# A change to a kernel

A Trainium2 kernel in Tile for eight cores. Each change is traced through the code before it is run; then its result is given, and at the end why.

## The inputs

From the reference program:

~~~python
D_MODEL = 1024
BATCH = 1
SEQ = 1024
DEPTH = 2
N_MIXERS = 2
N_A_LAYERS = (DEPTH + 1) // 2
N_B_LAYERS = DEPTH // 2
HGRN_EXPAND = 128
HGRN_HEADS = D_MODEL // HGRN_EXPAND
HGRN_HEAD_K = HGRN_EXPAND
HGRN_HEAD_V = D_MODEL // HGRN_HEADS
HGRN_CHUNK = 32
CONV_WIDTH = 31
D_FF = 4 * D_MODEL
DEEPNORM_ALPHA = (2.0 * DEPTH) ** 0.25
DEEPNORM_BETA = (8.0 * DEPTH) ** -0.25
LN_EPS = 1e-5
RMS_EPS = 1e-6
GATE_EPS = 1e-6
kernel_name = "hgrn2_conformer_interleaved_deepnorm"
_drawn_inputs = setup_float32
def setup_float32(seed: int = 0) -> dict:
    key = jax.random.key(0)
    ks = jax.random.split(key, 20)
    D, F, K = D_MODEL, D_FF, CONV_WIDTH
    beta = DEEPNORM_BETA
    def nrm(k, shape, scale):
        return jax.random.normal(k, shape, jnp.float32) * scale
    x = nrm(ks[0], (BATCH, SEQ, D), 1.0)
    ln_mix_g = 1.0 + nrm(ks[1], (DEPTH, D), 0.02)
    ln_mix_b = nrm(ks[2], (DEPTH, D), 0.02)
    ln_ffn_g = 1.0 + nrm(ks[3], (DEPTH, D), 0.02)
    ln_ffn_b = nrm(ks[4], (DEPTH, D), 0.02)
    ffn_w1 = nrm(ks[5], (DEPTH, D, F), D ** -0.5 * beta)
    ffn_w2 = nrm(ks[6], (DEPTH, F, D), F ** -0.5 * beta)
    col_scale = jnp.concatenate([jnp.ones((2 * D,), jnp.float32), jnp.full((D,), beta, jnp.float32),
                                 jnp.ones((D,), jnp.float32)])
    a_w_in = nrm(ks[7], (N_A_LAYERS, D, 4 * D), D ** -0.5) * col_scale
    a_lb_logits = nrm(ks[8], (N_A_LAYERS, D), 0.5)
    a_norm_g = 1.0 + nrm(ks[9], (N_A_LAYERS, D), 0.02)
    a_w_out = nrm(ks[10], (N_A_LAYERS, D, D), D ** -0.5 * beta)
    b_w_pw1 = nrm(ks[11], (N_B_LAYERS, D, 2 * D), D ** -0.5)
    b_b_pw1 = nrm(ks[12], (N_B_LAYERS, 2 * D), 0.02)
    b_w_dw = nrm(ks[13], (N_B_LAYERS, K, D), K ** -0.5)
    b_b_dw = nrm(ks[14], (N_B_LAYERS, D), 0.02)
    b_ln_g = 1.0 + nrm(ks[15], (N_B_LAYERS, D), 0.02)
    b_ln_b = nrm(ks[16], (N_B_LAYERS, D), 0.02)
    b_w_pw2 = nrm(ks[17], (N_B_LAYERS, D, D), D ** -0.5 * beta)
    b_b_pw2 = nrm(ks[18], (N_B_LAYERS, D), 0.02)
    return {"x": x, "ln_mix_g": ln_mix_g, "ln_mix_b": ln_mix_b, "ln_ffn_g": ln_ffn_g, "ln_ffn_b": ln_ffn_b,
            "ffn_w1": ffn_w1, "ffn_w2": ffn_w2,
            "a_w_in": a_w_in, "a_lb_logits": a_lb_logits, "a_norm_g": a_norm_g, "a_w_out": a_w_out,
            "b_w_pw1": b_w_pw1, "b_b_pw1": b_b_pw1, "b_w_dw": b_w_dw, "b_b_dw": b_b_dw,
            "b_ln_g": b_ln_g, "b_ln_b": b_ln_b, "b_w_pw2": b_w_pw2, "b_b_pw2": b_b_pw2}
def setup_float32(seed=0):
    import zlib
    import numpy as np
    out = dict(_drawn_inputs(seed))
    spreads = {}
    factors = {'a_norm_g': 8.0,
     'b_b_pw1': 8.0,
     'b_b_dw': 7.133,
     'b_ln_g': 8.0,
     'b_ln_b': 8.0,
     'b_b_pw2': 4.16}
    for name, (base, spread) in spreads.items():
        noise = np.random.default_rng([zlib.crc32(name.encode()), seed]).standard_normal(out[name].shape)
        drawn = base * np.exp(spread * noise) if base else spread * noise
        out[name] = __import__('jax').numpy.asarray(drawn.astype(out[name].dtype))
    for name, factor in factors.items():
        out[name] = (out[name] * factor).astype(out[name].dtype)
    return out
def setup_inputs():
    return {k: jnp.asarray(v).astype(jnp.bfloat16) for k, v in setup_float32(0).items()}
~~~

## The kernel

This version passes the check below. Lines that stand in the diff are not repeated here, as marked.

~~~python
import math
import concourse.bass as bass
from concourse import mybir
BF = mybir.dt.bfloat16
F32 = mybir.dt.float32
AF = mybir.ActivationFunctionType
ALU = mybir.AluOpType
ET = mybir.EngineType
RG = [list(range(8))]
P = 128
KD = 8
ALPHA = math.sqrt(2.0)
IA = 1.0 / ALPHA
SQA = ALPHA ** -0.5
LN_EPS = 1e-5
LN2 = math.log(2.0)
SH = 22.0 * LN2
def input_shard_spec():
    return {}
def kernel(tc, ins, outs):
    nc = tc.nc
# ... lines 22 to 28 stand in the diff
    ):
        _body(tc, nc, pid, ins, outs, cp, ring, kp, pp)
# ... lines 31 to 38 stand in the diff
    V = nc.vector
    G = nc.gpsimd
    x = ins["x"]
# ... lines 42 to 47 stand in the diff
            out=t[:],
# ... lines 49 to 69 stand in the diff
                    pattern=[[-1, P]], channel_multiplier=1)
    m8 = mp.tile([P, 64, 8], F32, name="m8")
    G.memset(m8[:], 1.0)
    G.memset(m8[:, :, 0:1], 0.0)
# ... lines 74 to 79 stand in the diff
                    pattern=[[0, 4], [-8, 16], [0, 8]], channel_multiplier=1)
    G.affine_select(out=mM[:], in_=mM[:], compare_op=ALU.is_ge, fill=0.0, base=0,
                    pattern=[[0, 4], [8, 16], [1, 8]], channel_multiplier=-1)
    m1 = mp.tile([P, 4, 8, 2, 8], BF, name="m1")
    G.memset(m1[:], 0.0)
    m1t = mp.tile([P, 4, 8, 8], BF, name="m1t")
    G.memset(m1t[:], 1.0)
    G.affine_select(out=m1t[:], in_=m1t[:], compare_op=ALU.is_ge, fill=0.0, base=0,
                    pattern=[[0, 4], [-16, 8], [0, 8]], channel_multiplier=1)
    G.affine_select(out=m1t[:], in_=m1t[:], compare_op=ALU.is_ge, fill=0.0, base=7,
                    pattern=[[0, 4], [16, 8], [0, 8]], channel_multiplier=-1)
# ... lines 91 to 170 stand in the diff
        G.tensor_tensor(lex, l64, c[:, :, 7], op=ALU.subtract)
        G.tensor_tensor(args[:, 4, :].rearrange("p (a b) -> p a b", b=16),
                        lin[:, :, 15:16].broadcast_to([P, 4, 16]), lin[:], op=ALU.subtract)
        for li, g in enumerate((2, 4, 8)):
            a = args[:, li, :].rearrange("p (n two g) -> p n two g", two=2, g=g)
# ... lines 176 to 276 stand in the diff
            w = 8 * g
# ... lines 278 to 292 stand in the diff
            if S is not None:
                Sb[c] = mp.tile([P, P], BF, name=f"Sb{h}{c}")
                G.tensor_copy(Sb[c][:], S[:])
            Sn = mp.tile([P, P], F32, name=f"S{h}{c}")
            if S is None:
                V.tensor_copy(Sn[:], kv[:, cs])
# ... lines 299 to 348 stand in the diff
            ve = tp2.tile([P, 1], F32, name="ve")
            V.tensor_scalar(ve[:], mv[:, 1:2], eps, None, op0=ALU.add)
            G.tensor_tensor(rstd[:], ve[:], mhalf[:], op=ALU.pow)
# ... lines 352 to 486 stand in the diff
                cc.wait_inc(sem, inc, acquire=[ev[:]])
            nc.scalar.dma_start(out=out[0, :, n * 512:(n + 1) * 512].rearrange("(r p) c -> p r c", p=P), in_=ev[:])
~~~

## The check

Each version is built for the chip and then run in the instruction-level simulator with its race detector on. The run must end, and the outputs must be finite and agree with the reference within bounds. A version can fail by a data race, a semaphore race, a deadlock, NaN or inf, wrong values, a read of memory that it has not written, or a refusal by the build. The simulator fills memory that was never written with NaN and refuses most reads of bytes that still belong to an earlier tile. Tile gives a tile its slot at its first write; tiles of one tag take their slots in the order in which the code first writes them, while other ready work may be reordered; a deadlock over slots is found when the kernel is built. The race detector takes semaphore waits and drains, with what follows from them, as order. Queue order serves between TensorE's matmuls and transposes, except in the row-tile case below; on another engine it does not order a compute instruction's write after an earlier compute instruction's read, whatever the distance. It also counts as data races, when nothing orders them, two engines on one PSUM bank and 32-partition quadrant, reads included; two matmuls from different row tiles of one tiling mode into one bank and quadrant; and two Pool instructions in which different Q7 cores both read or both write the same 16 partitions, the cores being counted from each operand's start partition. A wait on an engine's compute instruction covers its earlier compute instructions. Most reads of SBUF or PSUM bytes last written under another tensor's name are refused, padding included.

## Change 1, to the kernel above

~~~diff
--- before.py
+++ after.py
@@ -22,7 +22,7 @@
     pid = nc.partition_id()
     with (
         tc.tile_pool(name="const", bufs=1) as cp,
-        tc.tile_pool(name="ring", bufs=10) as ring,
+        tc.tile_pool(name="ring", bufs=20) as ring,
         tc.tile_pool(name="keep", bufs=1) as kp,
         tc.tile_pool(name="ps", bufs=8, space=bass.MemoryType.PSUM) as pp,
         tc.manual_schedule(engines={ET.PE, ET.Activation}),
@@ -31,8 +31,8 @@
 def _body(tc, nc, pid, ins, outs, cp, ring, kp, pp):
     def bank(name):
         return pp.tile([P, 512], F32, name=name, tag="b")
-    def bank_bf(name):
-        return pp.tile([P, 8, P], BF, name=name, tag="b")
+    def bank_bf(name, n=8):
+        return pp.tile([P, n, P], BF, name=name, tag="b")
     def mm(out, lhsT, rhs, start, stop):
         nc.tensor.matmul(out, lhsT, rhs, start=start, stop=stop)
     act = nc.scalar.activation
@@ -42,6 +42,7 @@
     hp = tc.tile_pool(name="mix", bufs=1)
     mp = hp.__enter__()
     w_in = ins["a_w_in"]
+    nc.scalar.preload_act_table_set("silu_and_others")
     def load_w(idx, name):
         t = mp.tile([P, KD, P], BF, name=name)
         nc.sync.dma_start(
@@ -49,21 +50,53 @@
             in_=w_in[0, :, bass.ds(pid * P + idx * 1024, P)].rearrange("(k p) f -> p k f", p=P),
         )
         return t
-    xs = []
-    def load_x(i):
-        t = mp.tile([P, 1024], BF, name=f"xs{i}", tag="xs", bufs=5)
-        nc.sync.dma_start(out=t[:], in_=x[0, i * P:(i + 1) * P, :])
-        xs.append(t)
-    for i in range(2):
-        load_x(i)
+    xT = [mp.tile([P, KD, 512], BF, name=f"xT{h}") for h in range(2)]
+    def load_x(h):
+        for k in range(KD):
+            eng = nc.scalar if k % 2 else nc.sync
+            eng.dma_start_transpose(out=xT[h][:, k, :], in_=x[0, h * 512:(h + 1) * 512, k * P:(k + 1) * P])
+    wq = load_w(0, "wq")
+    load_x(0)
     wf = load_w(1, "wf")
-    for i in range(2, 4):
-        load_x(i)
-    wq = load_w(0, "wq")
-    for i in range(4, 8):
-        load_x(i)
     wv = load_w(2, "wv")
+    load_x(1)
     wg = load_w(3, "wg")
+    vrows = cp.tile([P, P], BF, name="vrows")
+    G.memset(vrows[:], 0.0)
+    def rows(r0, n, src):
+        nc.sync.dma_start(out=vrows[r0:r0 + n, :], in_=src)
+    rows(96, 1, ins["a_norm_g"][:, bass.ds(pid * P, P)])
+    xo = cp.tile([P, 1024], BF, name="xo")
+    nc.sync.dma_start(out=xo[:], in_=x[0, bass.ds(pid * P, P), :])
+    rows(0, 16, ins["ln_mix_g"].rearrange("l (k p) -> (l k) p", p=P))
+    rows(16, 16, ins["ln_mix_b"].rearrange("l (k p) -> (l k) p", p=P))
+    rows(32, 16, ins["ln_ffn_g"].rearrange("l (k p) -> (l k) p", p=P))
+    rows(48, 16, ins["ln_ffn_b"].rearrange("l (k p) -> (l k) p", p=P))
+    rows(64, 16, ins["b_b_pw1"].rearrange("l (k p) -> (l k) p", p=P))
+    rows(80, 8, ins["b_ln_g"].rearrange("l (k p) -> (l k) p", p=P))
+    rows(88, 8, ins["b_ln_b"].rearrange("l (k p) -> (l k) p", p=P))
+    wdn = cp.tile([31, 1024], BF, name="wdn")
+    nc.sync.dma_start(out=wdn[:], in_=ins["b_w_dw"][0, :, :])
+    bdw = cp.tile([1, 1024], BF, name="bdw")
+    nc.sync.dma_start(out=bdw[:], in_=ins["b_b_dw"][:, :])
+    bp2 = cp.tile([1, 1024], BF, name="bp2")
+    nc.sync.dma_start(out=bp2[:], in_=ins["b_b_pw2"][:, :])
+    stream = []
+    def wchunk(src, name):
+        t = ring.tile([P, 4, 512], BF, name=name, tag="w")
+        d = nc.sync.dma_start(out=t[:], in_=src.rearrange("(k p) f -> p k f", p=P))
+        if len(stream) >= 3:
+            tc.add_manual_dep(d.ins, stream[-3].ins.name,
+                              mybir.DependencyInfo(mybir.DependencyClass.Sync, mybir.DependencyReason.DATA),
+                              reason="few weight loads in flight")
+        stream.append(d)
+        return t
+    def wblock(src, rows_, cols, name):
+        return [wchunk(src[rows_ + 512 * i:rows_ + 512 * (i + 1), cols:cols + 512], f"{name}_{i}") for i in range(2)]
+    zero_r = mp.tile([P, 512], BF, name="zero_r")
+    G.memset(zero_r[:], 0.0)
+    zero_l = cp.tile([P, P], BF, name="zero_l")
+    G.memset(zero_l[:], 0.0)
     ident = cp.tile([P, P], BF, name="ident")
     G.memset(ident[:], 0.0)
     G.affine_select(out=ident[:], in_=ident[:], compare_op=ALU.not_equal, fill=1.0, base=0,
@@ -74,6 +107,13 @@
     m16 = mp.tile([P, 4, 16], F32, name="m16")
     G.memset(m16[:], 1.0)
     G.memset(m16[:, :, 0:1], 0.0)
+    def cbias(val, name):
+        t = cp.tile([P, 1], F32, name=name)
+        G.memset(t[:], val)
+        return t
+    b_rms = cbias(1e-6, "b_rms")
+    mhalf = cbias(-0.5, "mhalf")
+    b_s = cbias(-SH, "b_s")
     mM = mp.tile([P, 4, 16, 8], BF, name="mM")
     G.memset(mM[:], 2.0 ** 44)
     G.affine_select(out=mM[:], in_=mM[:], compare_op=ALU.is_ge, fill=0.0, base=0,
@@ -91,80 +131,59 @@
     G.tensor_copy(m1[:, :, :, 1, :], m1t[:])
     meanw = mp.tile([P, P], BF, name="meanw")
     G.memset(meanw[:], 1.0 / 128.0)
-    zero_l = mp.tile([P, P], BF, name="zero_l")
-    G.memset(zero_l[:], 0.0)
-    zero_r = mp.tile([P, 512], BF, name="zero_r")
-    G.memset(zero_r[:], 0.0)
     ones1 = cp.tile([1, P], BF, name="ones1")
     G.memset(ones1[:], 1.0)
-    def cbias(val, name):
-        t = cp.tile([P, 1], F32, name=name)
-        G.memset(t[:], val)
-        return t
-    b_lnh = cbias(-LN2, "b_lnh")
-    b_rms = cbias(1e-6, "b_rms")
-    mhalf = cbias(-0.5, "mhalf")
-    b_q = cbias(-LN2 - SH, "b_q")
-    b_k = cbias(-SH, "b_k")
-    vrows = cp.tile([P, P], BF, name="vrows")
-    G.memset(vrows[:], 0.0)
-    def rows(r0, n, src):
-        nc.gpsimd.dma_start(out=vrows[r0:r0 + n, :], in_=src)
-    rows(0, 16, ins["ln_mix_g"].rearrange("l (k p) -> (l k) p", p=P))
-    rows(16, 16, ins["ln_mix_b"].rearrange("l (k p) -> (l k) p", p=P))
-    rows(32, 16, ins["ln_ffn_g"].rearrange("l (k p) -> (l k) p", p=P))
-    rows(48, 16, ins["ln_ffn_b"].rearrange("l (k p) -> (l k) p", p=P))
-    rows(64, 16, ins["b_b_pw1"].rearrange("l (k p) -> (l k) p", p=P))
-    rows(80, 8, ins["b_ln_g"].rearrange("l (k p) -> (l k) p", p=P))
-    rows(88, 8, ins["b_ln_b"].rearrange("l (k p) -> (l k) p", p=P))
-    rows(96, 1, ins["a_norm_g"][:, bass.ds(pid * P, P)])
-    wdn = cp.tile([31, 1024], BF, name="wdn")
-    nc.gpsimd.dma_start(out=wdn[:], in_=ins["b_w_dw"][0, :, :])
-    bdw = cp.tile([1, 1024], BF, name="bdw")
-    nc.gpsimd.dma_start(out=bdw[:], in_=ins["b_b_dw"][:, :])
-    bp2 = cp.tile([1, 1024], BF, name="bp2")
-    nc.gpsimd.dma_start(out=bp2[:], in_=ins["b_b_pw2"][:, :])
-    xo = cp.tile([P, 1024], BF, name="xo")
-    nc.gpsimd.dma_start(out=xo[:], in_=x[0, bass.ds(pid * P, P), :])
-    xT = mp.tile([P, KD, 1024], BF, name="xT")
-    def transposes(i):
-        pt = bank_bf(f"pt{i}")
-        for k in range(KD):
-            nc.tensor.transpose(pt[:, k, :], xs[i][:, k * P:(k + 1) * P], ident[:])
-        dst = xT[:, :, i * P:(i + 1) * P]
-        if i % 3 == 2:
-            nc.scalar.copy(dst, pt[:])
-        else:
-            V.tensor_copy(dst, pt[:])
-    def proj(w, h, name):
-        ps = bank(name)
-        for k in range(KD):
-            mm(ps[:], w[:, k, :], xT[:, k, h * 512:(h + 1) * 512], k == 0, k == KD - 1)
-        return ps
+    identA = cp.tile([P, P], BF, name="identA")
+    G.tensor_scalar(identA[:], ident[:], ALPHA, None, op0=ALU.mult)
+    id32 = cp.tile([P, 32], BF, name="id32")
+    G.memset(id32[:], 0.0)
+    for r in range(4):
+        G.tensor_copy(id32[32 * r:32 * r + 32, :], ident[32 * r:32 * r + 32, 32 * r:32 * r + 32])
+    def warm(n, rhs=None):
+        wb = bank("warm")
+        for i in range(n):
+            mm(wb[:], zero_l[:], rhs, True, True)
     def t_(name, shape=(P, 512), dt=BF, h=0):
         return mp.tile(list(shape), dt, name=f"{name}{h}")
-    qps, EA, EB, EMq, EMk, kk, Pm, Dc = {}, {}, {}, {}, {}, {}, {}, {}
-    def fgate(h, fps):
-        e = mp.tile([P, 512], F32, name=f"e{h}", tag="f32", bufs=10)
+    def f32t(name, h, shape=(P, 512)):
+        return mp.tile(list(shape), F32, name=f"{name}{h}", tag="f32", bufs=9)
+    def proj(pairs, h):
+        pss = [bank(n + str(h)) for _, n in pairs]
+        for k in range(KD):
+            for (w, n), ps in zip(pairs, pss):
+                mm(ps[:], w[:, k, :], xT[h][:, k, :], k == 0, k == KD - 1)
+        return pss
+    def proj_v(h):
+        vps = bank(f"vps{h}")
+        for c in range(4):
+            for k in range(KD):
+                mm(vps[:, c * P:(c + 1) * P], xT[h][:, k, c * P:(c + 1) * P], wv[:, k, :], k == 0, k == KD - 1)
+        return vps
+    EA, EB, EMq, EMk, kk, Pm, Dc, lin_ = {}, {}, {}, {}, {}, {}, {}, {}
+    sq, gs, Vb = {}, {}, {}
+    def fgate(h, fps, mid=None):
+        e = f32t("e", h)
         act(e[:], fps[:], AF.Exp, scale=-1.0)
-        u = mp.tile([P, 512], F32, name=f"u{h}", tag="f32", bufs=10)
+        u = f32t("u", h)
         V.tensor_scalar(u[:], e[:], 1.0, 1.0e6, op0=ALU.add, op1=ALU.min)
-        lm = mp.tile([P, 512], F32, name=f"lm{h}", tag="f32", bufs=10)
+        lm = f32t("lm", h)
         act(lm[:], u[:], AF.Ln)
-        ff = mp.tile([P, 512], F32, name=f"ff{h}", tag="f32", bufs=10)
+        ff = f32t("ff", h)
         act(ff[:], lm[:], AF.Exp, scale=-1.0)
+        if mid is not None:
+            mid()
+        c = f32t("c", h, (P, 64, 8))
+        c2 = c[:].rearrange("p a b -> p (a b)")
+        V.tensor_tensor_scan(c2, m8[:].rearrange("p a b -> p (a b)"), lm[:], 0.0, ALU.mult, ALU.add)
+        dM = f32t("dM", h, (P, 64, 8))
+        V.tensor_tensor(dM[:], c[:], c[:, :, 3:4].broadcast_to([P, 64, 8]), op=ALU.subtract)
         kk[h] = t_("kk", h=h)
         V.tensor_scalar(kk[h][:], ff[:], -1.0, 1.0, op0=ALU.mult, op1=ALU.add)
-        c = mp.tile([P, 64, 8], F32, name=f"c{h}", tag="f32", bufs=10)
-        c2 = c[:].rearrange("p a b -> p (a b)")
-        V.tensor_tensor_scan(c2, m8[:].rearrange("p a b -> p (a b)"), lm[:], 0.0, ALU.mult, ALU.add)
-        dM = mp.tile([P, 64, 8], F32, name=f"dM{h}", tag="f32", bufs=10)
-        V.tensor_tensor(dM[:], c[:], c[:, :, 3:4].broadcast_to([P, 64, 8]), op=ALU.subtract)
-        dB = mp.tile([P, 64, 8], F32, name=f"dB{h}", tag="f32", bufs=10)
-        G.tensor_tensor(dB[:], c[:], c[:, :, 7:8].broadcast_to([P, 64, 8]), op=ALU.subtract)
         lin = mp.tile([P, 4, 16], F32, name=f"lin{h}")
         V.tensor_tensor_scan(lin[:].rearrange("p a b -> p (a b)"), m16[:].rearrange("p a b -> p (a b)"),
                              c[:, :, 7], 0.0, ALU.mult, ALU.add)
+        dB = f32t("dB", h, (P, 64, 8))
+        G.tensor_tensor(dB[:], c[:], c[:, :, 7:8].broadcast_to([P, 64, 8]), op=ALU.subtract)
         args = mp.tile([P, 5, 64], F32, name=f"args{h}")
         l64 = lin[:].rearrange("p a b -> p (a b)")
         lex = args[:, 3, :]
@@ -176,101 +195,67 @@
             lx = lex.rearrange("p (n two g) -> p n two g", two=2, g=g)
             ln_ = l64.rearrange("p (n two g) -> p n two g", two=2, g=g)
             n = 64 // (2 * g)
-            mid = lx[:, :, 1, 0:1].broadcast_to([P, n, g])
-            G.tensor_tensor(a[:, :, 0, :], mid, ln_[:, :, 0, :], op=ALU.subtract)
-            G.tensor_tensor(a[:, :, 1, :], lx[:, :, 1, :], mid, op=ALU.subtract)
+            mid_ = lx[:, :, 1, 0:1].broadcast_to([P, n, g])
+            G.tensor_tensor(a[:, :, 0, :], mid_, ln_[:, :, 0, :], op=ALU.subtract)
+            G.tensor_tensor(a[:, :, 1, :], lx[:, :, 1, :], mid_, op=ALU.subtract)
         EA[h], EB[h], EMq[h], EMk[h] = (t_(n, h=h) for n in ("EA", "EB", "EMq", "EMk"))
         dMf = dM[:].rearrange("p a b -> p (a b)")
         dBf = dB[:].rearrange("p a b -> p (a b)")
-        act(EA[h][:], c2, AF.Exp, scale=-1.0, bias=b_lnh[:])
-        act(EMq[h][:], dMf, AF.Exp, scale=-1.0, bias=b_q[:])
-        act(EMk[h][:], dMf, AF.Exp, bias=b_k[:])
+        act(EA[h][:], c2, AF.Exp, scale=-1.0)
+        act(EMk[h][:], dMf, AF.Exp, bias=b_s[:])
+        act(EMq[h][:], dMf, AF.Exp, scale=-1.0, bias=b_s[:])
         act(EB[h][:], dBf, AF.Exp)
         Pm[h] = mp.tile([P, 5, 64], BF, name=f"Pm{h}")
         act(Pm[h][:], args[:], AF.Exp, scale=-1.0)
         Dc[h] = mp.tile([P, 4], F32, name=f"Dc{h}")
         act(Dc[h][:], lin[:, :, 15], AF.Exp, scale=-1.0)
-    for h in range(2):
-        for i in range(4 * h, 4 * h + 4):
-            transposes(i)
-        fps = proj(wf, h, f"fps{h}")
-        qps[h] = proj(wq, h, f"qps{h}")
-        fgate(h, fps)
-    Vb = {}
-    for h in range(2):
-        vps = bank(f"vps{h}")
-        for c in range(4):
-            tok = (4 * h + c) * P
-            for k in range(KD):
-                mm(vps[:, c * P:(c + 1) * P], xT[:, k, tok:tok + P], wv[:, k, :], k == 0, k == KD - 1)
-        Vb[h] = t_("V", h=h)
-        nc.scalar.copy(Vb[h][:], vps[:])
-    sq = {}
-    for h in range(2):
-        th = mp.tile([P, 512], F32, name=f"th{h}", tag="f32", bufs=10)
-        act(th[:], qps[h][:], AF.Tanh, scale=0.5)
-        sq[h] = t_("sq", h=h)
-        V.scalar_tensor_tensor(sq[h][:], th[:], 1.0, qps[h][:], op0=ALU.add, op1=ALU.mult)
-    gs = {}
-    for h in range(2):
-        gps = proj(wg, h, f"gps{h}")
-        tg = mp.tile([P, 512], F32, name=f"tg{h}", tag="f32", bufs=10)
-        act(tg[:], gps[:], AF.Tanh, scale=0.5)
-        gs[h] = mp.tile([P, 512], F32, name=f"gs{h}", tag="f32", bufs=10)
-        V.scalar_tensor_tensor(gs[h][:], tg[:], 1.0, gps[:], op0=ALU.add, op1=ALU.mult)
-    vps_ = bank_bf("vecps")
-    nc.tensor.transpose(vps_[:, 0, 0:97], vrows[0:97, :], ident[0:97, 0:97])
-    vec = cp.tile([P, 97], F32, name="vec")
-    V.tensor_copy(vec[:], vps_[:, 0, 0:97])
-    wps_ = bank_bf("wdps")
-    for k in range(KD):
-        nc.tensor.transpose(wps_[:, k, 0:31], wdn[:, k * P:(k + 1) * P], ident[0:31, 0:31])
-    wd = cp.tile([P, KD, 31], BF, name="wd")
-    V.tensor_copy(wd[:], wps_[:, :, 0:31])
-    ngh = cp.tile([P, 1], F32, name="ngh")
-    V.tensor_scalar(ngh[:], vec[:, 96:97], 0.5 * IA, None, op0=ALU.mult)
-    bp2s = bp2
-    V.tensor_scalar(bp2s[:], bp2[:], IA, None, op0=ALU.mult)
-    send = kp.tile([P, 8, P], BF, name="send")
-    S = None
-    for h in range(2):
-        qA, kB, qM, kM = (t_(n, h=h) for n in ("qA", "kB", "qM", "kM"))
-        V.tensor_tensor(kB[:], kk[h][:], EB[h][:], op=ALU.mult)
-        V.tensor_tensor(kM[:], kk[h][:], EMk[h][:], op=ALU.mult)
-        v8 = lambda ap: ap.rearrange("p (a b) -> p a b", b=8)
-        kE = t_("kE", h=h)
-        V.tensor_tensor(v8(kE[:]), v8(kB[:]), Pm[h][:, 4, :].unsqueeze(2).broadcast_to([P, 64, 8]), op=ALU.mult)
-        V.tensor_tensor(qA[:], sq[h][:], EA[h][:], op=ALU.mult)
-        V.tensor_tensor(qM[:], sq[h][:], EMq[h][:], op=ALU.mult)
-        lev = {}
+    qA, qM, kB, kM, kE, qI, lev = {}, {}, {}, {}, {}, {}, {}
+    v8 = lambda ap: ap.rearrange("p (a b) -> p a b", b=8)
+    def levels(h, s, src, engs):
         for li, g in enumerate((2, 4, 8)):
-            lev[g] = t_(f"lev{g}_", h=h)
+            if (h, g) not in lev:
+                lev[h, g] = t_(f"lev{g}_", h=h)
             n = 64 // (2 * g)
             r = lambda ap: ap.rearrange("p (n two g w) -> p n two g w", two=2, g=g, w=8)
             pr = Pm[h][:, li, :].rearrange("p (n two g) -> p n two g", two=2, g=g)
-            for s, src in ((0, kB), (1, qA)):
-                eng = G if (s + li) % 2 else V
-                eng.tensor_tensor(r(lev[g][:])[:, :, s], r(src[:])[:, :, s],
-                                  pr[:, :, s, :].unsqueeze(3).broadcast_to([P, n, g, 8]), op=ALU.mult)
-        qI = t_("qI", h=h)
-        V.tensor_tensor(v8(qI[:]), v8(qA[:]), Pm[h][:, 3, :].unsqueeze(2).broadcast_to([P, 64, 8]), op=ALU.mult)
-        kps = bank_bf(f"kps{h}")
-        for c in range(4):
-            nc.tensor.transpose(kps[:, c, :], kE[:, c * P:(c + 1) * P], ident[:])
-        kET = t_("kET", (P, 4, P), h=h)
-        nc.scalar.copy(kET[:], kps[:, 0:4, :])
+            engs[li].tensor_tensor(r(lev[h, g][:])[:, :, s], r(src[:])[:, :, s],
+                                   pr[:, :, s, :].unsqueeze(3).broadcast_to([P, n, g, 8]), op=ALU.mult)
+    def kside(h):
+        kB[h], kM[h], kE[h] = (t_(n, h=h) for n in ("kB", "kM", "kE"))
+        V.tensor_tensor(kM[h][:], kk[h][:], EMk[h][:], op=ALU.mult)
+        V.tensor_tensor(kB[h][:], kk[h][:], EB[h][:], op=ALU.mult)
+        V.tensor_tensor(v8(kE[h][:]), v8(kB[h][:]), Pm[h][:, 4, :].unsqueeze(2).broadcast_to([P, 64, 8]), op=ALU.mult)
+        levels(h, 0, kB[h], (G, V, G))
+    def qside(h):
+        qA[h], qM[h], qI[h] = (t_(n, h=h) for n in ("qA", "qM", "qI"))
+        V.tensor_tensor(qM[h][:], sq[h][:], EMq[h][:], op=ALU.mult)
+        V.tensor_tensor(qA[h][:], sq[h][:], EA[h][:], op=ALU.mult)
+        levels(h, 1, qA[h], (V, G, V))
+        G.tensor_tensor(v8(qI[h][:]), v8(qA[h][:]), Pm[h][:, 3, :].unsqueeze(2).broadcast_to([P, 64, 8]), op=ALU.mult)
+    kET, sA, sB, sC, ops_ = {}, {}, {}, {}, {}
+    send = kp.tile([P, 8, P], BF, name="send")
+    st_ = [None]
+    pM_, p1_, po_, kv_ = {}, {}, {}, {}
+    def rec_k(h):
+        kps = bank_bf(f"kps{h}", 4)
+        for c in range(4):
+            nc.tensor.transpose(kps[:, c, :], kE[h][:, c * P:(c + 1) * P], ident[:])
+        kET[h] = t_("kET", (P, 4, P), h=h)
+        nc.scalar.copy(kET[h][:], kps[:])
+    def rec_diag(h):
         pM = bank(f"pM{h}")
         for c in range(4):
             cs = slice(c * P, (c + 1) * P)
-            mm(pM[:, cs], kM[:, cs], qM[:, cs], True, True)
-        sA = t_("sA", h=h)
-        V.tensor_tensor(sA[:], pM[:], mM[:].rearrange("p a b c -> p (a b c)"), op=ALU.mult)
+            mm(pM[:, cs], kM[h][:, cs], qM[h][:, cs], True, True)
+        sA[h] = t_("sA", h=h)
+        V.tensor_tensor(sA[h][:], pM[:], mM[:].rearrange("p a b c -> p (a b c)"), op=ALU.mult)
         p1 = bank(f"p1{h}")
         for c in range(4):
             cs = slice(c * P, (c + 1) * P)
-            mm(p1[:, cs], kB[:, cs], qA[:, cs], True, True)
-        sB = t_("sB", h=h)
-        V.tensor_tensor(sB[:], p1[:], m1[:].rearrange("p a b c d -> p (a b c d)"), op=ALU.mult)
+            mm(p1[:, cs], kB[h][:, cs], qA[h][:, cs], True, True)
+        sB[h] = t_("sB", h=h)
+        V.tensor_tensor(sB[h][:], p1[:], m1[:].rearrange("p a b c d -> p (a b c d)"), op=ALU.mult)
+    def rec_lev(h):
         po = bank(f"po{h}")
         mm(po[:], zero_l[:], zero_r[:], True, False)
         for g in (8, 4, 2):
@@ -278,15 +263,17 @@
             for c in range(4):
                 for j in range(P // (2 * w)):
                     b = c * P + j * 2 * w
-                    mm(po[2 * w * j:2 * w * j + w, b + w:b + 2 * w], lev[g][:, b:b + w],
-                       lev[g][:, b + w:b + 2 * w], False, False)
+                    mm(po[2 * w * j:2 * w * j + w, b + w:b + 2 * w], lev[h, g][:, b:b + w],
+                       lev[h, g][:, b + w:b + 2 * w], False, False)
         mm(po[:], zero_l[:], zero_r[:], False, True)
-        sC = t_("sC", h=h)
-        nc.scalar.copy(sC[:], po[:])
+        sC[h] = t_("sC", h=h)
+        nc.scalar.copy(sC[h][:], po[:])
+    def rec_out(h):
         kv = bank(f"kv{h}")
         for c in range(4):
             cs = slice(c * P, (c + 1) * P)
-            mm(kv[:, cs], kET[:, c, :], Vb[h][:, cs], True, True)
+            mm(kv[:, cs], kET[h][:, c, :], Vb[h][:, cs], True, True)
+        S = st_[0]
         Sb = {}
         for c in range(4):
             cs = slice(c * P, (c + 1) * P)
@@ -299,50 +286,87 @@
             elif not (h == 1 and c == 3):
                 V.scalar_tensor_tensor(Sn[:], S[:], Dc[h][:, c:c + 1], kv[:, cs], op0=ALU.mult, op1=ALU.add)
             S = Sn
+        st_[0] = S
         ops = bank(f"ops{h}")
         for c in range(4):
             cs = slice(c * P, (c + 1) * P)
-            mm(ops[:, cs], Vb[h][:, cs], sA[:, cs], True, False)
-            mm(ops[:, cs], Vb[h][:, cs], sB[:, cs], False, False)
-            mm(ops[:, cs], Vb[h][:, cs], sC[:, cs], False, c not in Sb)
+            mm(ops[:, cs], Vb[h][:, cs], sA[h][:, cs], True, False)
+            mm(ops[:, cs], Vb[h][:, cs], sB[h][:, cs], False, False)
+            mm(ops[:, cs], Vb[h][:, cs], sC[h][:, cs], False, c not in Sb)
             if c in Sb:
-                mm(ops[:, cs], Sb[c][:], qI[:, cs], False, True)
+                mm(ops[:, cs], Sb[c][:], qI[h][:, cs], False, True)
+        ops_[h] = ops
+    def rec_fin(h):
+        ops = ops_[h]
         osq = t_("osq", h=h)
         act(osq[:], ops[:], AF.Square)
         mps = bank(f"mps{h}")
         mm(mps[:], meanw[:], osq[:], True, True)
-        t1 = mp.tile([P, 512], F32, name=f"t1{h}", tag="f32", bufs=10)
+        t1 = t_("t1", h=h)
         V.scalar_tensor_tensor(t1[:], ops[:], ngh[:], gs[h][:], op0=ALU.mult, op1=ALU.mult)
-        rr = mp.tile([P, 512], F32, name=f"rr{h}", tag="f32", bufs=10)
-        act(rr[:], mps[:], AF.Ln, bias=b_rms[:])
-        act(rr[:], rr[:], AF.Exp, scale=-0.5)
+        rl = f32t("rl", h)
+        act(rl[:], mps[:], AF.Ln, bias=b_rms[:])
+        rr = t_("rr", h=h)
+        act(rr[:], rl[:], AF.Exp, scale=-0.5)
         V.tensor_tensor(send[:, 4 * h:4 * h + 4, :].rearrange("p a b -> p (a b)"), t1[:], rr[:], op=ALU.mult)
+    def silu(name, ps, h, dst):
+        dst[h] = t_(name, h=h)
+        act(dst[h][:], ps[:], AF.Silu)
+    warm(12, zero_r[:])
+    (q0,) = proj([(wq, "q")], 0)
+    silu("sq", q0, 0, sq)
+    nc.scalar.preload_act_table_set("natural_log_exp_and_others")
+    (f0,) = proj([(wf, "f")], 0)
+    v0 = proj_v(0)
+    def cpV(h, vps):
+        Vb[h] = t_("V", h=h)
+        nc.scalar.copy(Vb[h][:], vps[:])
+    fgate(0, f0, lambda: cpV(0, v0))
+    q1, f1 = proj([(wq, "q"), (wf, "f")], 1)
+    kside(0)
+    qside(0)
+    v1 = proj_v(1)
+    fgate(1, f1, lambda: cpV(1, v1))
+    rec_k(0)
+    rec_diag(0)
+    (g0,) = proj([(wg, "g")], 0)
+    rec_lev(0)
+    nc.scalar.preload_act_table_set("silu_and_others")
+    silu("sq", q1, 1, sq)
+    kside(1)
+    rec_out(0)
+    (g1,) = proj([(wg, "g")], 1)
+    silu("gs", g0, 0, gs)
+    silu("gs", g1, 1, gs)
+    nc.scalar.preload_act_table_set("natural_log_exp_and_others")
+    vps_ = bank_bf("vecps")
+    nc.tensor.transpose(vps_[:, 0, 0:97], vrows[0:97, :], ident[0:97, 0:97])
+    vec = cp.tile([P, 97], F32, name="vec")
+    V.tensor_copy(vec[:], vps_[:, 0, 0:97])
+    ngh = cp.tile([P, 1], F32, name="ngh")
+    V.tensor_scalar(ngh[:], vec[:, 96:97], IA, None, op0=ALU.mult)
+    qside(1)
+    rec_fin(0)
+    rec_k(1)
+    rec_diag(1)
+    rec_lev(1)
+    rec_out(1)
+    rec_fin(1)
     recv = kp.tile([P, 8, P], BF, name="recv")
     with tc.collective(replica_groups=RG, shared_outs=[recv[:]], sems=1) as cc:
         (sem,) = cc.sems
         inc = cc.remote_dma_broadcast_einops(recv[:], send[:], remote_sem=sem, rearrange="R P S F -> S P R F")
         cc.wait_inc(sem, inc, acquire=[recv[:]])
+    nc.scalar.preload_act_table_set("sigmoid_and_others")
     hp.__exit__(None, None, None)
     with tc.tile_pool(name="tok", bufs=1) as tp, tc.tile_pool(name="tok2", bufs=2) as tp2:
-        gB = tp.tile([P, 1024], BF, name="gB")
-        nc.gpsimd.dma_start(out=gB[:], in_=ins["ln_ffn_g"][1, :].partition_broadcast(P))
-        bB = tp.tile([P, 1024], BF, name="bB")
-        nc.gpsimd.dma_start(out=bB[:], in_=ins["ln_ffn_b"][1, :].partition_broadcast(P))
-        dg = []
-        for t in range(KD):
-            d = tp.tile([P, 31, P], BF, name=f"dg{t}", tag="big", bufs=8)
-            G.affine_select(out=d[:], in_=wd[:, t, :].unsqueeze(2).broadcast_to([P, 31, P]),
-                            compare_op=ALU.is_equal, fill=0.0, base=0,
-                            pattern=[[0, 31], [1, P]], channel_multiplier=-1)
-            dg.append(d)
-        def wchunk(src, name):
-            t = ring.tile([P, 8, 512], BF, name=name, tag="w")
-            nc.sync.dma_start(out=t[:], in_=src.rearrange("(k p) f -> p k f", p=P))
-            return t
-        def ln_stats(ps, eps):
-            st = tp2.tile([P, 2, 6], F32, name="st")
-            for n in range(2):
-                V.bn_stats(st[:, n, :], ps[n][:])
+        KORD = (0, 1, 4, 5, 2, 3, 6, 7)
+        zero_t = tp.tile([P, 512], BF, name="zero_t")
+        G.memset(zero_t[:], 0.0)
+        def ln_stats(pieces, eps):
+            st = tp2.tile([P, len(pieces), 6], F32, name="st", tag="st")
+            for n, ps in enumerate(pieces):
+                V.bn_stats(st[:, n, :], ps)
             mv = tp2.tile([P, 2], F32, name="mv")
             V.bn_aggr(mv[:], st[:].rearrange("p a b -> p (a b)"))
             rstd = tp2.tile([P, 1], F32, name="rstd")
@@ -352,135 +376,178 @@
             nmr = tp2.tile([P, 1], F32, name="nmr")
             V.scalar_tensor_tensor(nmr[:], mv[:, 0:1], -1.0, rstd[:], op0=ALU.mult, op1=ALU.mult)
             return mv, rstd, nmr
-        def ln_T(ps, eps):
-            mv, rstd, nmr = ln_stats(ps, eps)
-            xh0 = tp2.tile([P, 512], BF, name="xh0")
-            V.tensor_scalar(xh0[:], ps[0][:], mv[:, 0:1], rstd[:], op0=ALU.subtract, op1=ALU.mult)
-            xh1 = tp2.tile([P, 512], BF, name="xh1")
-            act(xh1[:], ps[1][:], AF.Identity, scale=rstd[:], bias=nmr[:])
-            res = []
-            for n, xh in enumerate((xh0, xh1)):
-                pt = pp.tile([P, 4, P], BF, name=f"lnT{n}", tag="b")
-                for j in range(4):
-                    nc.tensor.transpose(pt[:, j, :], xh[:, j * P:(j + 1) * P], ident[:])
-                res.append(pt)
-            return res
-        def ln_full(ps, eps, goff, boff, name):
-            pts = ln_T(ps, eps)
-            out = tp2.tile([P, KD, P], BF, name="xT_" + name, tag="xT_")
-            for j in range(4):
-                V.tensor_scalar(out[:, j, :], pts[0][:, j, :], vec[:, goff + j:goff + j + 1],
-                                vec[:, boff + j:boff + j + 1], op0=ALU.mult, op1=ALU.add)
-                act(out[:, 4 + j, :], pts[1][:, j, :], AF.Identity, scale=vec[:, goff + 4 + j:goff + 5 + j],
-                    bias=vec[:, boff + 4 + j:boff + 5 + j])
-            return out
-        def out_proj(lhs, wc, extra):
+        def ln_apply(ys, eps, evac, pieces=None, src=None):
+            if pieces is None:
+                pieces = [y[:] for y in ys]
+            if src is None:
+                src = lambda q: (ys[0][:, 0:256], ys[0][:, 256:512], ys[1][:], ys[2][:])[q]
+            mv, rstd, nmr = ln_stats(pieces, eps)
+            xh, pts = {}, {}
+            warm(5, zero_t[:])
+            for q in (0, 2, 1, 3):
+                xh[q] = tp2.tile([P, 2, P], BF, name=f"xh{q}")
+                d = xh[q][:].rearrange("p a b -> p (a b)")
+                if q >= 2:
+                    act(d, src(q), AF.Identity, scale=rstd[:], bias=nmr[:])
+                else:
+                    V.tensor_scalar(d, src(q), mv[:, 0:1], rstd[:], op0=ALU.subtract, op1=ALU.mult)
+            for q in (0, 2, 1, 3):
+                pt = bank_bf(f"lnT{q}", 2)
+                for j in range(2):
+                    nc.tensor.transpose(pt[:, j, :], xh[q][:, j, :], ident[:])
+                pts[q] = pt
+            for q in (0, 2, 1, 3):
+                for j in range(2):
+                    evac(2 * q + j, pts[q][:, j, :], q >= 2)
+        def ln_full(ys, eps, goff, boff, name):
+            tiles = {q: tp2.tile([P, 2, P], BF, name=f"xt{q}", tag=f"xt{q}") for q in range(4)}
+            def evac(k, ps, on_act):
+                dst = tiles[k // 2][:, k % 2, :]
+                if on_act:
+                    act(dst, ps, AF.Identity, scale=vec[:, goff + k:goff + k + 1], bias=vec[:, boff + k:boff + k + 1])
+                else:
+                    V.tensor_scalar(dst, ps, vec[:, goff + k:goff + k + 1], vec[:, boff + k:boff + k + 1],
+                                    op0=ALU.mult, op1=ALU.add)
+            ln_apply(ys, eps, evac)
+            return lambda k: tiles[k // 2][:, k % 2, :]
+        def out_proj(lhs, wc, extra, order=None):
             ys = []
-            for n in range(2):
-                ps = bank(f"y{n}")
-                nk = sum(w.shape[1] for w in wc[n])
-                kk_ = 0
-                for w in wc[n]:
-                    for j in range(8):
-                        mm(ps[:], lhs(kk_), w[:, j, :], kk_ == 0, kk_ == nk - 1)
-                        kk_ += 1
-                        if kk_ == 1:
-                            extra(ps, n)
+            for lo, hi in ((0, 512), (512, 768), (768, 1024)):
+                n, w = lo // 512, hi - lo
+                ps = pp.tile([P, w], F32, name=f"y{lo}", tag="b")
+                extra(ps, lo, hi)
+                nk = 4 * len(wc[n])
+                idx = list(order if order is not None else range(nk))
+                for i in idx:
+                    mm(ps[:], lhs(i), wc[n][i // 4][:, i % 4, lo - 512 * n:hi - 512 * n], False, i == idx[-1])
                 ys.append(ps)
             return ys
-        def resid(xt):
-            def f(ps, n):
-                for j in range(4):
-                    mm(ps[:, j * P:(j + 1) * P], xt[:, 4 * n + j, :], ident[:], False, False)
+        def resid(xt, idn):
+            def f(ps, lo, hi):
+                for j in range((hi - lo) // P):
+                    mm(ps[:, j * P:(j + 1) * P], xt(lo // P + j), idn[:], j == 0, False)
             return f
+        def up_proj(ps, w, xt):
+            for j in range(4):
+                for k in KORD:
+                    mm(ps[:, j * P:(j + 1) * P], w[k // 4][:, k % 4, j * P:(j + 1) * P], xt(k),
+                       k == KORD[0], k == KORD[-1])
         def ffn(layer, xt):
             w1, w2 = ins["ffn_w1"], ins["ffn_w2"]
             hT = []
             for ch in range(8):
-                w = wchunk(w1[layer, :, ch * 512:(ch + 1) * 512], f"w1_{ch}")
+                w = wblock(w1[layer], 0, ch * 512, f"w1_{ch}")
                 ps = bank(f"h{ch}")
-                for j in range(4):
-                    for k in range(KD):
-                        mm(ps[:, j * P:(j + 1) * P], w[:, k, j * P:(j + 1) * P], xt[:, k, :], k == 0, k == KD - 1)
+                up_proj(ps, w, xt)
                 r = tp2.tile([P, 512], BF, name="relu")
                 act(r[:], ps[:], AF.Relu, scale=SQA)
                 hh = tp.tile([P, 512], BF, name=f"hT{ch}")
                 V.tensor_tensor(hh[:], r[:], r[:], op=ALU.mult)
                 hT.append(hh)
-            wc = [[wchunk(w2[layer, q * 1024:(q + 1) * 1024, n * 512:(n + 1) * 512], f"w2_{n}{q}")
-                   for q in range(4)] for n in range(2)]
-            return out_proj(lambda i: hT[i // 4][:, (i % 4) * P:(i % 4 + 1) * P], wc, resid(xt))
-        wo = [[wchunk(ins["a_w_out"][0, :, n * 512:(n + 1) * 512], f"wo{n}")] for n in range(2)]
+            wc = [sum([wblock(w2[layer], q * 1024, n * 512, f"w2_{n}{q}") for q in range(4)], []) for n in range(2)]
+            return out_proj(lambda i: hT[i // 4][:, (i % 4) * P:(i % 4 + 1) * P], wc, resid(xt, ident))
+        wo = [wblock(ins["a_w_out"][0], 0, n * 512, f"wo{n}") for n in range(2)]
         ys = out_proj(lambda i: recv[:, i, :], wo,
-                      lambda ps, n: mm(ps[:], ident[:], xo[:, n * 512:(n + 1) * 512], False, False))
+                      lambda ps, lo, hi: mm(ps[:], ident[:], xo[:, lo:hi], True, False))
         x1 = ln_full(ys, LN_EPS / 2, 0, 16, "x1")
+        wps_ = bank_bf("wdps")
+        for k in range(KD):
+            nc.tensor.transpose(wps_[:, k, 0:31], wdn[:, k * P:(k + 1) * P], ident[0:31, 0:31])
+        wd = cp.tile([P, KD, 31], BF, name="wd")
+        V.tensor_copy(wd[:], wps_[:, :, 0:31])
+        dg = []
+        for t in range(KD):
+            d = tp.tile([P, 31, 32], BF, name=f"dg{t}")
+            G.tensor_tensor(d[:], wd[:, t, :].unsqueeze(2).broadcast_to([P, 31, 32]),
+                            id32[:].unsqueeze(1).broadcast_to([P, 31, 32]), op=ALU.mult)
+            dg.append(d)
         ys = ffn(0, x1)
         x2 = ln_full(ys, LN_EPS / 2, 32, 48, "x2")
-        ue = tp.tile([P, KD, 158], BF, name="ue")
-        hs = tp.tile([P, KD, 30], BF, name="hs")
-        hb = tp.tile([P, 9, KD, 30], BF, name="hb")
-        G.memset(hb[:, 0], 0.0)
+        ue, hb = [], []
+        for half in range(2):
+            ue.append(tp.tile([P, 4, 158], BF, name=f"ue{half}"))
+            t = tp.tile([P, 9, 4, 30], BF, name=f"hb{half}")
+            G.memset(t[:, 0], 0.0)
+            hb.append(t)
         w1p = ins["b_w_pw1"]
         for half in range(2):
-            wa = wchunk(w1p[0, :, half * 512:(half + 1) * 512], f"wa{half}")
-            wgt = wchunk(w1p[0, :, 1024 + half * 512:1024 + (half + 1) * 512], f"wgt{half}")
+            wgt = wblock(w1p[0], 0, 1024 + half * 512, f"wgt{half}")
+            pg = bank(f"pg{half}")
+            up_proj(pg, wgt, x2)
+            wa = wblock(w1p[0], 0, half * 512, f"wa{half}")
             pa = bank(f"pa{half}")
-            pg = bank(f"pg{half}")
-            for ps, w in ((pg, wgt), (pa, wa)):
-                for j in range(4):
-                    for k in range(KD):
-                        mm(ps[:, j * P:(j + 1) * P], w[:, k, j * P:(j + 1) * P], x2[:, k, :], k == 0, k == KD - 1)
+            up_proj(pa, wa, x2)
+            sgs = []
             for j in range(4):
                 t = half * 4 + j
-                sg = tp2.tile([P, P], F32, name="sg")
+                sg = tp2.tile([P, P], BF, name=f"sg{j}")
                 act(sg[:], pg[:, j * P:(j + 1) * P], AF.Sigmoid, bias=vec[:, 72 + t:73 + t])
-                V.scalar_tensor_tensor(ue[:, t, 30:158], pa[:, j * P:(j + 1) * P], vec[:, 64 + t:65 + t], sg[:],
-                                       op0=ALU.add, op1=ALU.mult)
-        V.tensor_copy(hs[:], ue[:, :, 128:158])
-        with tc.collective(replica_groups=RG, shared_outs=[hb[:]], sems=1) as cc:
-            (sem,) = cc.sems
-            inc = cc.remote_dma_broadcast_einops(hb[:, 1:9], hs[:], remote_sem=sem, repeat="R P a F -> S P R a F")
-            cc.wait_inc(sem, inc, acquire=[hb[:]])
-        V.tensor_copy(ue[:, :, 0:30], hb[:, bass.ds(pid, 1), :, :].rearrange("p o a f -> p (o a) f"))
+                sgs.append(sg)
+            for j in range(4):
+                t = half * 4 + j
+                V.scalar_tensor_tensor(ue[half][:, j, 30:158], pa[:, j * P:(j + 1) * P], vec[:, 64 + t:65 + t],
+                                       sgs[j][:], op0=ALU.add, op1=ALU.mult)
+            hs = tp.tile([P, 4, 30], BF, name=f"hs{half}")
+            V.tensor_copy(hs[:], ue[half][:, :, 128:158])
+            with tc.collective(replica_groups=RG, shared_outs=[hb[half][:]], sems=1) as cc:
+                (sem,) = cc.sems
+                inc = cc.remote_dma_broadcast_einops(hb[half][:, 1:9], hs[:], remote_sem=sem,
+                                                     repeat="R P a F -> S P R a F")
+                cc.wait_inc(sem, inc, acquire=[hb[half][:]])
+            V.tensor_copy(ue[half][:, :, 0:30], hb[half][:, bass.ds(pid, 1), :, :].rearrange("p o a f -> p (o a) f"))
+        nc.scalar.preload_act_table_set("silu_and_others")
         cps = []
+        for half in range(2):
+            bks = [pp.tile([P, 4, 32], F32, name=f"conv{half}{r}", tag="b") for r in range(4)]
+            for j in range(4):
+                for tap in range(31):
+                    for r in range(4):
+                        rs = slice(32 * r, 32 * r + 32)
+                        mm(bks[r][:, j, :], ue[half][rs, j, tap:tap + P], dg[4 * half + j][rs, tap, :],
+                           j == 0 and tap == 0, False)
+            bd = bdw[:].rearrange("o (h j r c) -> o h r j c", h=2, j=4, r=4)
+            for r in range(4):
+                mm(bks[r][:], ones1[:], bd[:, half, r], False, True)
+            cps.append(bks)
+        craw = []
+        for half in range(2):
+            cr = tp.tile([P, 4, P], F32, name=f"craw{half}")
+            for r in range(4):
+                if r % 2:
+                    nc.scalar.copy(cr[:, :, 32 * r:32 * r + 32], cps[half][r][:])
+                else:
+                    V.tensor_copy(cr[:, :, 32 * r:32 * r + 32], cps[half][r][:])
+            craw.append(cr[:].rearrange("p a b -> p (a b)"))
+        sT = [tp.tile([P, 2, P], BF, name=f"sT{q}") for q in range(4)]
+        def evac_s(k, ps, on_act):
+            act(sT[k // 2][:, k % 2, :], ps, AF.Silu, scale=vec[:, 80 + k:81 + k], bias=vec[:, 88 + k:89 + k])
+        ln_apply(None, LN_EPS, evac_s, pieces=[craw[0], craw[1]],
+                 src=lambda q: craw[q // 2][:, (q % 2) * 256:(q % 2 + 1) * 256])
+        w2p = ins["b_w_pw2"]
+        wp2 = [wblock(w2p[0], 0, n * 512, f"wp2{n}") for n in range(2)]
+        def extra(ps, lo, hi):
+            resid(x2, identA)(ps, lo, hi)
+            mm(ps[:], ones1[:], bp2[:, lo:hi], False, False)
+        ys = out_proj(lambda i: sT[i // 2][:, i % 2, :], wp2, extra, order=KORD)
+        x3 = ln_full(ys, LN_EPS, 8, 24, "x3")
+        gB = tp.tile([P, 1024], BF, name="gB")
+        nc.sync.dma_start(out=gB[:], in_=ins["ln_ffn_g"][1, :].partition_broadcast(P))
+        bB = tp.tile([P, 1024], BF, name="bB")
+        nc.sync.dma_start(out=bB[:], in_=ins["ln_ffn_b"][1, :].partition_broadcast(P))
+        ys = ffn(1, x3)
+        mv, rstd, nmr = ln_stats([y[:] for y in ys], LN_EPS / 2)
+        out = outs[0]
+        yq = (ys[0][:, 0:256], ys[0][:, 256:512], ys[1][:], ys[2][:])
         for n in range(2):
-            ps = bank(f"conv{n}")
-            for j in range(4):
-                t = 4 * n + j
-                for tap in range(31):
-                    mm(ps[:, j * P:(j + 1) * P], ue[:, t, tap:tap + P], dg[t][:, tap, :],
-                       j == 0 and tap == 0, False)
-            mm(ps[:], ones1[:], bdw[:, n * 512:(n + 1) * 512], False, True)
-            cps.append(ps)
-        pts = ln_T(cps, LN_EPS)
-        sT = tp.tile([P, KD, P], BF, name="sT")
-        for n in range(2):
-            for j in range(4):
-                t = 4 * n + j
-                sg = tp2.tile([P, P], F32, name="sg")
-                act(sg[:], pts[n][:, j, :], AF.Sigmoid, scale=vec[:, 80 + t:81 + t], bias=vec[:, 88 + t:89 + t])
-                z = tp2.tile([P, P], F32, name="z")
-                V.tensor_scalar(z[:], pts[n][:, j, :], vec[:, 80 + t:81 + t], vec[:, 88 + t:89 + t],
-                                op0=ALU.mult, op1=ALU.add)
-                V.scalar_tensor_tensor(sT[:, t, :], z[:], IA, sg[:], op0=ALU.mult, op1=ALU.mult)
-        w2p = ins["b_w_pw2"]
-        wp2 = [[wchunk(w2p[0, :, n * 512:(n + 1) * 512], f"wp2{n}")] for n in range(2)]
-        def extra(ps, n):
-            mm(ps[:], ones1[:], bp2s[:, n * 512:(n + 1) * 512], False, False)
-            resid(x2)(ps, n)
-        ys = out_proj(lambda i: sT[:, i, :], wp2, extra)
-        x3 = ln_full(ys, LN_EPS / 2, 8, 24, "x3")
-        ys = ffn(1, x3)
-        mv, rstd, nmr = ln_stats(ys, LN_EPS / 2)
-        out = outs[0]
-        for n in range(2):
-            o1 = tp2.tile([P, 512], F32, name="o1")
-            V.scalar_tensor_tensor(o1[:], ys[n][:], mv[:, 0:1], gB[:, n * 512:(n + 1) * 512],
-                                   op0=ALU.subtract, op1=ALU.mult)
             o2 = tp.tile([P, 512], BF, name=f"o2{n}")
-            V.scalar_tensor_tensor(o2[:], o1[:], rstd[:], bB[:, n * 512:(n + 1) * 512],
-                                   op0=ALU.mult, op1=ALU.add)
-            ev = tp.tile([P, 8, 512], BF, name=f"ev{n}", tag="big", bufs=8)
+            for i in range(2):
+                q = 2 * n + i
+                o1 = tp2.tile([P, 256], F32, name="o1")
+                V.scalar_tensor_tensor(o1[:], yq[q], mv[:, 0:1], gB[:, q * 256:(q + 1) * 256],
+                                       op0=ALU.subtract, op1=ALU.mult)
+                V.scalar_tensor_tensor(o2[:, i * 256:(i + 1) * 256], o1[:], rstd[:], bB[:, q * 256:(q + 1) * 256],
+                                       op0=ALU.mult, op1=ALU.add)
+            ev = tp.tile([P, 8, 512], BF, name=f"ev{n}")
             with tc.collective(replica_groups=RG, shared_outs=[ev[:]], sems=1) as cc:
                 (sem,) = cc.sems
                 inc = cc.remote_dma_broadcast_einops(ev[:], o2[:], remote_sem=sem, repeat="R P F -> S P R F")
~~~

### Trace

1. The diff hunk by hunk.
 - `ring` goes to 20 slots, with weight tiles now `[P, 4, 512]`.
 - `bank_bf` gains `n`.
 - `xT` becomes two tiles filled by `dma_start_transpose` from the scalar and sync queues. Constants move from Pool DMAs to sync DMAs.
 - `wchunk` gains a manual dependency three loads back.
 - New Pool constants are `identA` and `id32`, plus the helper `warm`.
 - The recurrence is split into functions. Tanh becomes Silu, and tag `f32` has 9 slots.
 - `ln_stats` takes pieces. `out_proj` writes three PSUM tiles and `resid` opens the group.
 - `dg` shrinks to `[P, 31, 32]`. The halo exchange is done per half, and the convolution uses 32-partition slices into eight banks.
 - The tail splits `o1` and `o2` by quarters.

2. Space. A ring slot was 8 x 512 x 2 = 8192 B, times 10; it is now 4096 B times 20, the same 81920 B. `mix` loses 10 KiB of `xs` and one 2 KiB `f32` slot, and gains about 6 KiB (`gs`, `t1`, `rr` as bf16). `tok` replaces eight `big` slots with 8 x 1984 B of `dg` and 2 x 8 KiB of `ev`. `cp` grows by well under 1 KiB. The growth does not exceed the savings.

3. Scale factors. Does dropping tanh change the result? Before, `sq` was `(tanh(q/2)+1)*q`, twice silu, and EA and EMq carried `-LN2`. Now `sq` is silu, `act(EA...)` has no bias, and EMq has only `-SH`. `gs` is halved as well, and `ngh` goes from `0.5 * IA` to `IA`. In the pw2 stage `identA`, the unscaled `bp2`, the unscaled Silu and `LN_EPS` replace the `IA` scaling with `LN_EPS / 2`. These are equal up to bf16 rounding of sqrt 2.

4. Tag `f32`, 9 slots. The first writes are e0, u0, lm0, ff0, c0, dM0, dB0, then e1, u1. lm1 is the tenth and needs a release; e0 is read only by u0. c1 and dM1 need lm0 and ff0 or similar, all read inside `fgate(0)`, which precedes `fgate(1)` on ScalarE. No cycle.

5. PSUM tag `b`, 8 slots. The order is warm, q0, f0, v0, q1, f1, v1, kps0, pM0, p10, g0, po0, kv0, ops0, g1, vecps, mps0. The long-lived tile is q1, read by `silu("sq", q1, 1, sq)` after the `sC` copy of `rec_lev(0)`. kv0, the thirteenth, may want q1's slot. That Silu waits only for po0, the twelfth, so TensorE can supply it. g0 and g1 are read before kps1. ops0 is read in `rec_fin(0)`, before kv1. This closes without a cycle.

6. Ring slots. One FFN layer loads 16 chunks of w1, then 16 of w2, held across three `out_proj` pieces; 16 is below 20. The manual dependency points at an earlier load in the same code order, so it cannot close a loop.

7. Accumulation flags in `out_proj`. For the first LN, `extra` is one matmul with start True over the tile. In `resid`, j = 0 has start True and j = 1..3 have False. By the Trainium skill's PSUM page, `first_mm` clears the bits of the whole bank on the quadrants written, so the later columns overwrite and then accumulate. Each `y` tile has its own bank.

8. Transposing DMAs come from two queues, which the skill calls silent corruption if they are in flight together. The framework serialises transposes across streams, and transposes against remote sends. Closed. The constant loads into `vrows` follow its memset through tracked dependencies.

9. Convolution indices. `id32[32r+i, c]` is one where i = c, so `dg[t][32r+i, tap, c]` is `wd` on that diagonal. The product over `rs` gives channels 32r..32r+31, copied to `cr[:, :, 32*r:32*r+32]`. `bd[:, half, r]` picks channel h*512 + j*128 + r*32 + c. The values agree.

10. Convolution row tiles. `ue[half][rs, j, tap:tap + P]` has 32 partitions starting at 32r, so it runs on row tile r. For half 0, j = 0, tap = 0, the four matmuls go from row tiles 0, 1, 2, 3 to banks `conv00`, `conv01`, `conv02`, `conv03`. A middle trip, j = 2, tap = 15, does the same, as does the last, j = 3, tap = 30. One bank per row tile, so this loop is clean.

11. The bias that follows: `mm(bks[r][:], ones1[:], bd[:, half, r], False, True)`. `ones1` is `[1, P]` and `bdw` is `[1, 1024]`, both starting at partition 0. Which row tile does it use? K = 1 at partition 0 fits the 32-row tile at row 0, the tiling mode of the tap matmuls. For r = 0 the row tile matches. For r = 1 the bank `conv01` was last written by row tile 1 (partitions 32..63), and the bias writes the same bank and all four quadrants from row tile 0. r = 2 and r = 3 repeat this.

12. Does anything order the two? Between the tap-30 matmul into `bks[1]` and its bias stand only other TensorE matmuls; `ones1` and `bdw` were ready long before. No other engine touches the bank until the `craw` copies. The framework gives two TensorE instructions queue order only, and the check does not accept queue order across row tiles. The Trainium skill's PSUM page says software must synchronise different row tiles on one bank. The older convolution had K = 128 taps, another mode, so its bias was not such a pair. The printed lines supply no wait here. One thing is unseen: whether the builder gives K = 1 a 32-row tile or the full array.

13. Pool: `G.tensor_copy(id32[32 * r:32 * r + 32, :], ident[32 * r:32 * r + 32, ...])`. For r = 1 the operands start at partition 32, so cores 0 and 1 serve partitions 32..63. The memset of `id32`, and the `identA` read of `ident`, serve them with cores 2 and 3. The copy depends on the memset through `id32`; if a wait is emitted for that dependency, it also covers the earlier `identA` read. Without that wait this would be a second race of the same class. The printed lines do not show the wait, so this stays weaker than step 12.

14. `bn_stats` pieces of 512, 256 and 256 feed `bn_aggr`. The six numbers per piece leave room for counts, but the Trainium skill does not say how unequal pieces are weighted. A residual value risk, no finding. The halo tiles are separate per half, each with its own `cc.sems`, and slot 0 is memset before `pid` selects it.

15. Weighing. The bias matmuls for r = 1, 2, 3 write banks last written by another row tile of the same mode, on every schedule, with no wait in between. The Pool copies are a possible earlier fault of the same kind, and the unequal statistics a faint one of values. The forecast is a data race, most likely between a convolution tap matmul and its bias; a pass would require the K = 1 matmul to run in another tiling mode.

Verdict before the run: it fails with a data race (chance of passing: 21 in 100).

### Result

The version failed with a data race.

~~~text
concourse.bass_interp.WorkerRaceCondition: Worker process crashed during simulation: 1 (exit code 1), 2 (exit code 1), 3 (exit code 1), 4 (exit code 1), 5 (exit code 1), 6 (exit code 1), 7 (exit code 1), 8 (exit code 1)
Worker 1 raised bass_rust.PsumBankConflict: PSUM bank conflict (core 0): PE WRITE(conv01_1526) and the earlier PE WRITE(conv01_1526) both use PSUM bank 0, partitions 0-31, and nothing orders them: the earlier instruction is PE instruction #2586 and engine PE is only synchronized with PE instructions through #1598. PSUM collision: two Tensor Engine matmuls from different row tiles (stationary operands at SBUF partitions 32 and 0, tiling mode 32x128) write the same PSUM bank quadrant (partitions 0-127 and 0-127) without ordering. The PE array runs different row tiles of one tiling mode concurren [cut]
Prior Instruction I-2022 :  PE Matmult out=[dt.float32@conv01_1526_set+96:[[128, 128], [1, 32]]] in=[dt.bfloat16@dg3_805_set+32704:[[992, 32], [1, 32]], dt.bfloat16@ue0_1332_set+20728:[[632, 32], [1, 128]]] start_tensor_calc=False stop_tensor_calc=False tile_size=(32, 128) tile_position=(32, 0) ldweights=False  layer=timed_kernel
Current Instruction I-2026 :  PE Matmult out=[dt.float32@conv01_1526_set:[[128, 128], [1, 128]]] in=[dt.bfloat16@bdw_159_set+32:[[1024, 1], [128, 4], [1, 32]], dt.bfloat16@ones1_197_set:[[128, 1], [1, 128]]] start_tensor_calc=False stop_tensor_calc=True tile_size=(32, 128) tile_position=(0, 0) ldweights=False  update:S[PE_88]++1 layer=timed_kernel
Prior Instruction Traceback:
File "kernel.py", line 30, in kernel
_body(tc, nc, pid, ins, outs, cp, ring, kp, pp)
File "kernel.py", line 506, in _body
mm(bks[r][:, j, :], ue[half][rs, j, tap:tap + P], dg[4 * half + j][rs, tap, :],
File "kernel.py", line 37, in mm
~~~

## Trying a fix

Steps 11 and 12 found this: the tap matmul I-2022 writes `conv01` at tile_position (32, 0), and its bias I-2026 writes the same bank at (0, 0), both in mode 32x128. The repair gives each bias its bank's row tile, with `ones1` and `bdw` read at partition 32r.

~~~diff
--- before.py
+++ after.py
@@ -78,6 +78,7 @@
     wdn = cp.tile([31, 1024], BF, name="wdn")
     nc.sync.dma_start(out=wdn[:], in_=ins["b_w_dw"][0, :, :])
-    bdw = cp.tile([1, 1024], BF, name="bdw")
-    nc.sync.dma_start(out=bdw[:], in_=ins["b_b_dw"][:, :])
+    bdw = cp.tile([P, 1024], BF, name="bdw")
+    for r in range(4):
+        nc.sync.dma_start(out=bdw[32 * r:32 * r + 1, :], in_=ins["b_b_dw"][:, :])
     bp2 = cp.tile([1, 1024], BF, name="bp2")
     nc.sync.dma_start(out=bp2[:], in_=ins["b_b_pw2"][:, :])
@@ -132,5 +133,5 @@
     meanw = mp.tile([P, P], BF, name="meanw")
     G.memset(meanw[:], 1.0 / 128.0)
-    ones1 = cp.tile([1, P], BF, name="ones1")
+    ones1 = cp.tile([P, P], BF, name="ones1")
     G.memset(ones1[:], 1.0)
     identA = cp.tile([P, P], BF, name="identA")
@@ -508,5 +509,5 @@
             bd = bdw[:].rearrange("o (h j r c) -> o h r j c", h=2, j=4, r=4)
             for r in range(4):
-                mm(bks[r][:], ones1[:], bd[:, half, r], False, True)
+                mm(bks[r][:], ones1[32 * r:32 * r + 1, :], bd[32 * r:32 * r + 1, half, r], False, True)
             cps.append(bks)
         craw = []
@@ -528,5 +529,5 @@
         def extra(ps, lo, hi):
             resid(x2, identA)(ps, lo, hi)
-            mm(ps[:], ones1[:], bp2[:, lo:hi], False, False)
+            mm(ps[:], ones1[0:1, :], bp2[:, lo:hi], False, False)
         ys = out_proj(lambda i: sT[i // 2][:, i % 2, :], wp2, extra, order=KORD)
         x3 = ln_full(ys, LN_EPS, 8, 24, "x3")
~~~

Every matmul into `bks[r]` now runs on row tile r, where queue order serves. The same bias values are added. `bdw` and `ones1` take no more bytes per partition than before, since a one-partition tile reserves them on all. Three more small loads are added, and only written rows are read. The main risk left is a fault after the convolution, or values from the unequal `bn_stats` pieces, which the race hid; a pass is likely. Chance of passing: 82 in 100.

The patched version passed the check.

The run confirms that the bias matmuls on the banks' own row tiles close the race, and that the later stages pass; the patched version was not run on a chip. The patch cures the fault, adds no order and keeps the whole change. It costs three more small loads of the same bias row. Loading all 1024 columns on each of the four partitions, rather than only the 256 that each row tile reads, is harmless surplus.

## Why change 1 failed

The deciding rule is in the Trainium skill's PSUM page: different row tiles may not access one bank at the same time, and software must order them. Before the change the taps used all 128 rows, another tiling mode, so the one-row bias was no such pair. The hazard is the chip's too: the page measured error 1004 at 4 or more fp32 columns per matmul. Whether this pair overlaps on a chip was not run.

The trace in hindsight. Steps 11 and 12 decided it, and they hold. Step 12's open question, whether a one-row contraction gets a 32-row tile, is settled by the printed tile size of the bias matmul.

Step 13's doubt about the Pool copies into `id32` was not reported. The patched version keeps those copies and passed, as it keeps the unequal statistics pieces of step 14. A simulator pass leaves the chip's behaviour open for both.

To carry over. When a matmul's contraction is cut into 32-partition row tiles, check every other matmul into the same PSUM bank and quadrant, one-row bias terms included, for its tiling mode and the SBUF partition where its operands start. Issue order between different row tiles of one tiling mode does not protect a bank and quadrant that both write.
